# A change to a kernel

A Trainium2 kernel in raw Bass. Each change is traced through the code before it is run; then its result is given, and at the end why.

## The inputs

From the reference program:

~~~python
D_MODEL = 1024
BATCH = 1
SEQ = 256
DEPTH = 1
D_MIX = 512
N_BRANCH = 3
GLA_HEADS = 4
GLA_DK = 64
GLA_DV = 128
GLA_RANK = 16
GLA_TAU = 16.0
GLA_CHUNK = 64
POOL_WINDOWS = (2, 4, 8, 16)
POOL_GROUPS = 4
POOL_GC = D_MIX // POOL_GROUPS
MOBA_HEADS = 8
MOBA_DH = D_MIX // MOBA_HEADS
MOBA_BLOCK = 256
MOBA_TOPK = 3
MOBA_QBLOCK = 128
D_FF = -(-8 * D_MODEL // (3 * 256)) * 256
EPS = 1e-6
NEG = -1e30
IN_SIZES = (GLA_HEADS * GLA_DK, GLA_HEADS * GLA_DK, GLA_HEADS * GLA_DV, GLA_RANK,
            GLA_HEADS * GLA_DV, D_MIX, D_MIX, D_MIX, D_MIX, N_BRANCH * D_MODEL)
D_IN = sum(IN_SIZES)
CHUNK = 64
NEG_BIG = -1e30
HG_HEADS = 8
HG_DK = 128
HG_DV = 128
HG_QK = HG_HEADS * HG_DK
HG_W = HG_HEADS * HG_DV
ML_HEADS = 4
ML_DQK = 128
ML_DV = 256
ML_CONV = 4
ML_QK = ML_HEADS * ML_DQK
ML_W = ML_HEADS * ML_DV
MB_HEADS = 16
MB_P = 64
MB_GROUPS = 4
MB_N = 128
MB_CONV = 4
MB_W = MB_HEADS * MB_P
MB_CONV_DIM = MB_W + 2 * MB_GROUPS * MB_N
D_FF_2 = 2816
FFN_CONV = 3
def setup_inputs(seed=0):
    out = dict(first_inputs(seed))
    for name, value in second_inputs(seed + 1).items():
        if name != "x":
            out[name + "_2"] = value
    return out
def setup_inputs(seed=0):
    import zlib
    import numpy as np
    out = dict(_drawn_inputs(seed))
    spreads = {}
    factors = {'hg_norm_g_2': 7.161,
     'ml_conv_b_2': 8.0,
     'ml_norm_g_2': 7.109,
     'mb_conv_b_2': 6.664,
     'mb_d_2': 4.949,
     'mb_norm_g_2': 3.735,
     'ffn_conv_b_2': 6.475,
     'norm2_g_2': 5.228}
    for name, (base, spread) in spreads.items():
        noise = np.random.default_rng([zlib.crc32(name.encode()), seed]).standard_normal(out[name].shape)
        drawn = base * np.exp(spread * noise) if base else spread * noise
        out[name] = jnp.asarray(drawn.astype(out[name].dtype))
    for name, factor in factors.items():
        out[name] = (out[name] * factor).astype(out[name].dtype)
    return out
~~~

## The kernel

This version passes the check below. Parts that the changes do not touch are left out, as marked.

~~~python
import concourse.bass as bass
from concourse import mybir
from contextlib import ExitStack
import numpy as np
F32 = mybir.dt.float32
F32R = mybir.dt.float32r
I32 = mybir.dt.int32
ACT = mybir.ActivationFunctionType
ALU = mybir.AluOpType
AX = mybir.AxisListType
T = 256
D = 1024
KT = D // 128
FF = 2816
FT = FF // 128
PW = 2048
EPS = 1e-6
NEG = -1e30
RING = 3
LEVELS = [128, 64, 32, 16, 8, 4, 2, 1]
GQ, GK, GR, GV = 0, 2, 4, 8
MQ, MK, MV = 12, 16, 20
PU, GATE1 = 24, 28
HQ, HFG, HI, HG, HK = 0, 8, 16, 24, 48
LQ, LK, LV, LO = 32, 36, 40, 24
XS, XB, XC, XZ = 0, 8, 12, 16
GATE2 = [32, 40, 32]
SQ = 40
POST_GAIN = {1: 32, 3: 32, 6: 12}
MASKS = 52
ROWS_W = 48
OUT = 0
POOL_TILES = 53
PAIRS1 = (
    [("B", "copy", GQ, 0.125)] + [("B", "copy", GK, 1.0)]
    + [("B", "copy", GR + 2 * j, 1.0) for j in range(2)]
    + [("A", "copyA", GV + j, 2) for j in range(2)]
    + [("B", "copy", MQ + 2 * j, 0.125) for j in range(2)]
    + [("B", "copy", MK + 2 * j, 1.0) for j in range(2)]
    + [("A", "copyA", MV + j, 2) for j in range(2)]
    + [("B", "copy", PU + 2 * j, 1.0) for j in range(2)]
    + [("B", "tanh", GATE1 + 2 * j, 0.5) for j in range(12)]
    + [("BR1", "mix1", j, 0) for j in range(6)]
    + [("T", "none", j, 0) for j in range(4)]
)
_order = "xoxoxoxxoxxx"
SSD_ORDER = [(what, _order[:n].count(what)) for n, what in enumerate(_order)]
LAST_O = _order.rindex("o")
PAIRS2 = (
    [("B", "copy", at + 2 * j, 1.0) for half in ((0, 1), (2, 3)) for at in (HFG, HQ) for j in half]
    + [("A", "copyA", at + j, 4) if at == HI else ("B", "copy", at + 2 * j, 1.0)
       for half in ((0, 1), (2, 3)) for at in (HI, HG) for j in half]
    + [("B", "conv", LQ + 2 * j, 2 * j) for j in range(4)]
    + [("A", "copyA", LV + j, 4) for j in range(4)]
    + [("B", "conv", XS + 2 * j, 8 + 2 * j) if what == "x" else ("B", "tanh", LO + 2 * j, 0.5) for what, j in SSD_ORDER]
    + [("B", "copy", XZ + 2 * j, 1.0) for j in range(4)]
    + [("B", "tanh", GATE2[0] + 2 * j, 0.5) for j in range(4)]
    + [("Y0", "mix2", j, 0) for j in range(4)]
    + [("B", "tanh", GATE2[1] + 2 * j, 0.5) for j in range(4)]
    + [("Y1", "mix2", j, 1) for j in range(4)]
    + [("B", "tanh", GATE2[2] + 2 * j, 0.5) for j in range(4)]
    + [("Y0", "mix2", j, 2) for j in range(4)]
    + [("T", "none", j, 0) for j in range(4)]
)
N1, N2, NF = len(PAIRS1), len(PAIRS2), FT + FT // 2
FFN1 = N1
BLK2 = N1 + NF
FFN2 = BLK2 + N2
NPAIRS = FFN2 + NF
PAIR = dict(enumerate(PAIRS1)) | {BLK2 + n: s for n, s in enumerate(PAIRS2)}
W_GLA, W_MOBA, W_BRANCH, W_OUT = (6, 8), (14, 12), (26, 6), (32, 4)
W_START = (0, 6)
W_HGRN, W_MLSTM, W_SSD, W_BRANCH2, W_OUT2 = (
    (BLK2 + first, n) for first, n in ((0, 24), (24, 16), (40, 20), (60, 4), (64, 4)))
Y0_READ = W_SSD[0] + 8
def taken(p):
    who = {"copy": "act_taken", "tanh": "act_taken", "copyA": "act_taken", "none": None}.get(PAIR[p][1], "dve_taken")
    act = ("copy", "tanh", "copyA")
    return who, sum((PAIR[x][1] in act) == (who == "act_taken") for x in PAIR if x <= p and PAIR[x][1] != "none")
COLS = {}
_n = 0
for _name, _k in (("norm_mix_pre", KT), ("norm_ffn_pre", KT),
                  ("gla_b_g", 2), ("gla_norm", 1), ("pool_scale", 4), ("norm1_g", KT), ("hg_norm", 1),
                  ("ml_norm", 2), ("mb_d", KT), ("mb_norm", KT), ("norm2_g", KT),
                  ("conv_b", 24), ("conv_w", 96), ("ffn_conv_b", 44), ("ffn_conv_w", 132)):
    COLS[_name] = _n
    _n += _k
NCOLS = _n
CIDENT, CLEVEL = 0, 128
CPAST = CLEVEL + 6 * 32
CHEAD, CINV = CPAST + 384, CPAST + 415
CSEL = CINV + 64
NCONST = CSEL + 20
def constants():
    c = np.zeros((128, NCONST), np.float32)
    s, t = np.arange(128)[:, None], np.arange(128)[None, :]
    c[:, CIDENT:CIDENT + 128] = np.eye(128)
    f, e = s % 32, t[:, 0:32]
    c[:, CLEVEL:CLEVEL + 32] = f == e
    for n, half in enumerate(LEVELS[3:]):
        same = (f // (2 * half)) == (e // (2 * half))
        c[:, CLEVEL + (n + 1) * 32:CLEVEL + (n + 2) * 32] = same & (f % (2 * half) < half) & (e % (2 * half) >= half)
    past = np.arange(256)[None, :]
    c[:, CPAST:CPAST + 128] = np.where(t <= s, t, NEG)
    c[:, CPAST + 128:CPAST + 384] = np.where(past <= s + 128, past, NEG)
    c[:, CHEAD + 15] = 1.0
    for g, w in enumerate((2, 4, 8, 16)):
        c[:, CINV + 16 * g:CINV + 16 * g + 16] = 1.0 / np.minimum(np.arange(16) + 1, w)
    for n in range(20):
        row, half = (n, 64 + n) if n < 16 else (32 + n - 16, 96 + n - 16)
        c[[row, half], CSEL + n] = 1.0
    return c
def causal_mask():
    s, t = np.arange(128)[:, None], np.arange(128)[None, :]
    return np.where(s <= t, 0.0, NEG).astype(np.float32)
def build(nc, *arrays):
    with ExitStack() as ctx:
        program(nc, ctx, *arrays)
def program(nc, ctx, stream, xt, cols, consts, masks, g1w, g2w, poolw, rows_w, rows, gains, out):
    def sb(name, shape, dt=F32):
        return ctx.enter_context(nc.sbuf_tensor(name, shape, dt))
    sems = {}
    def S(name):
        if name not in sems:
            sems[name] = ctx.enter_context(nc.semaphore(name))
        return sems[name]
    raw = sb("raw", [128, RING, PW])
    whi = sb("whi", [128, RING, PW], F32R)
    wlo = sb("wlo", [128, RING, PW], F32R)
    X = sb("X", [128, 2, D])
    HF = sb("HF", [128, KT, T])
    XH = sb("XH", [128, KT, T], F32R)
    XL = sb("XL", [128, KT, T], F32R)
    y_at = nc.sbuf_base
    Y = sb("Y", [128, 32, T], F32R)
    U = nc.alloc_sbuf_tensor_at("U", [128, 16, T], F32, offset=y_at + 16 * T * 4)
    P = sb("P", [128, POOL_TILES, T])
    C = sb("C", [128, NCONST])
    CR = sb("CR", [128, 276], F32R)
    PC = sb("PC", [128, NCOLS])
    G1W = sb("G1W", [128, KT * 16])
    RW = sb("RW", [68, 8])
    SC = sb("SC", [128, 128])
    R = sb("R", [36, 7 * T])
    RF = sb("RF", [128, 384], F32R)
    SM = R[0:16, 0:3 * T]
    LR = R[32:36, 0:6 * T].rearrange("p (a t) -> p a t", a=6)
    DR = R[0:16, 3 * T:7 * T].rearrange("p (a t) -> p a t", a=4)
    G2W, PLW = U[0:16, 4:5, :].rearrange("p a t -> p (a t)"), U[:, 6:8, :].rearrange("p a t -> p (a t)")
    pp = [ctx.enter_context(nc.psum_tensor(f"pp{i}", [128, 512], F32)) for i in range(RING)]
    pm = ctx.enter_context(nc.psum_tensor("pm", [128, 5 * 512], F32))
    arrived = [S(f"weights_arrived{i}") for i in range(RING)]
    hi_ready, lo_ready, pair_done = (S(n) for n in ("hi_ready", "lo_ready", "pair_done"))
    conv_started = S("conv_started")
    ident = C[:, CIDENT:CIDENT + 128]
    def col(name, i=0):
        return PC[:, COLS[name] + i:COLS[name] + i + 1]
    CHUNKS = [(0, 0), (0, 1), (1, 0), (1, 1)]
    def scaled(h, c):
        return P[:, OUT + 4 * h + 2 * c:OUT + 4 * h + 2 * c + 2, :].rearrange("p a t -> p (a t)")
    def chunk(h, c):
        return X[:, h, c * 512:c * 512 + 512]
    block = ctx.enter_context(nc.Block())
    @block.sync
    def _(sp):
        def load(p, slot):
            src = stream[p] if isinstance(p, int) else stream[bass.ds(p, 1), :, :].rearrange("a p n -> p (a n)")
            sp.dma_start(raw[:, slot, :], src).then_inc(arrived[slot], 16)
# ... lines 169 to 190 left out
    def bank(n):
        return pm[:, n * 512:(n + 1) * 512]
    def split_hi(act, p, slot, turn):
        act.wait_ge(arrived[slot], turn * 16 + 16)
        if not isinstance(p, int) or p >= RING:
            act.wait_ge(pair_done, p - (RING - 1))
        act.activation(whi[:, slot, :], raw[:, slot, :], ACT.Copy).then_inc(hi_ready, 1)
    def split_lo(dve, p, slot):
        dve.wait_ge(hi_ready, p + 1)
        if not isinstance(p, int) or p >= RING:
            dve.wait_ge(pair_done, p - (RING - 1))
        dve.tensor_tensor(wlo[:, slot, :], raw[:, slot, :], whi[:, slot, :].bitcast(F32), ALU.subtract).then_inc(lo_ready, 1)
    def three_passes(pe, dst, lhs, rhs, first, last, **kw):
        for n, (a, b) in enumerate(((lhs[0], rhs[0]), (lhs[0], rhs[1]), (lhs[1], rhs[0]))):
            done = pe.matmul(dst, a, b, start=first and n == 0, stop=last and n == 2, **kw)
        return done
    def first_pair(pe, slot, rewrite):
        for need, passes in (("x_hi", ((whi, XH), (wlo, XH))), ("x_lo", ((whi, XL),))):
            for k in range(KT):
                if k % 2 == 0:
                    pe.wait_ge(S(need), 4 * rewrite + k // 2 + 1)
                for half in range(2):
                    at = k * 256 + half * 128
                    for w, x in passes:
                        done = pe.matmul(pp[slot][:, half * 256:half * 256 + 256], w[:, slot, at:at + 128], x[:, k, :],
                                         start=need == "x_hi" and k == 0 and half == 0 and w is whi,
                                         stop=need == "x_lo" and k == KT - 1, skip_group_check=True)
        done.then_inc(pair_done, 1)
# ... lines 219 to 252 left out
    def out_pair(pe, p, slot, n, rewrite):
        kh, c = divmod(n, 2)
        pe.wait_ge(lo_ready, p + 1)
        if n == 1:
            last = max(x for x in PAIR if x < p - 1)
            who, count = taken(last)
            pe.wait_ge(S(who), count)
# ... lines 260 to 268 left out
        done.then_inc(pair_done, 1)
    def token_passes(pe, dst, slot, k, h, at, first, last):
        t = slice(h * 128, h * 128 + 128)
        pe.matmul(dst, XH[:, k, t], whi[:, slot, at:at + 512], start=first, stop=False, skip_group_check=True)
        pe.matmul(dst, XH[:, k, t], wlo[:, slot, at:at + 512], start=False, stop=False, skip_group_check=True)
        return pe.matmul(dst, XL[:, k, t], whi[:, slot, at:at + 512], start=False, stop=last, skip_group_check=True)
    def evac_act(act, p, spec):
# ... lines 276 to 279 left out
        if kind == "copy":
            act.activation(P[:, at:at + 2, :], ps[:, :].rearrange("p (a t) -> p a t", a=2), ACT.Copy,
                           scale=arg).then_inc(S("act_taken"), 1)
        elif kind == "tanh":
            act.activation(P[:, at:at + 2, :], ps[:, :].rearrange("p (a t) -> p a t", a=2), ACT.Tanh,
                           scale=arg).then_inc(S("act_taken"), 1)
        elif kind == "copyA":
            act.activation(P[:, at:at + arg + 1:arg, :], ps[:, :].rearrange("p (a t) -> p a t", a=2),
                           ACT.Copy).then_inc(S("act_taken"), 1)
        elif kind == "conv":
            for h in range(2):
# ... lines 291 to 293 left out
    def evac_dve(dve, p, spec):
# ... lines 295 to 328 left out
        elif kind == "mix1":
# ... lines 330 to 341 left out
            for g, (m, br) in enumerate(groups):
                if g == 3:
                    dve.wait_ge(*own)
                if br:
# ... lines 346 to 348 left out
                    else:
                        link(dve, i)
    def wait_evac(eng, p, of=("act_taken", "dve_taken")):
        found = {}
        for x in PAIR:
            if x <= p and taken(x)[0]:
                who, n = taken(x)
                found[who] = n
        for who, n in found.items():
            if who in of:
                eng.wait_ge(S(who), n)
    chains = {}
    def mark(eng, ins):
        name = "chain_" + chains["names"][id(eng)]
        chains[name] = chains.get(name, 0) + 1
        ins.then_inc(S(name), 1)
        return chains[name]
    def settled(eng, n):
        eng.wait_ge(S("chain_" + chains["names"][id(eng)]), n)
    def link(eng, ins):
        settled(eng, mark(eng, ins))
    class Stream:
        def __init__(self, eng, who):
            self.eng, self.who, self.p = eng, who, 0
            chains.setdefault("names", {})[id(eng)] = who
        def start(self):
            for p in range(2):
                if self.who == "act":
                    split_hi(self.eng, p, p, 0)
                elif self.who == "dve":
                    split_lo(self.eng, p, p)
        def ahead(self, p):
            if p + 2 < NPAIRS:
                if self.who == "act":
                    split_hi(self.eng, p + 2, (p + 2) % RING, (p + 2) // RING)
                elif self.who == "dve":
                    split_lo(self.eng, p + 2, (p + 2) % RING)
        def evac(self, p):
            if p in PAIR:
                if self.who == "act":
                    evac_act(self.eng, p, PAIR[p])
                elif self.who == "dve":
                    evac_dve(self.eng, p, PAIR[p])
        def go(self, n=1):
            for _ in range(n):
                p = self.p
                if p >= self.stop:
                    return
                if self.who == "pe" and PAIR[p][0] == "T":
                    out_pair(self.eng, p, p % RING, PAIR[p][2], self.rewrite)
                elif self.who == "pe":
                    if p - RING in PAIR:
                        who, n = taken(p - RING)
                        self.eng.wait_ge(S(who), n)
                    pair_matmuls(self.eng, p, p % RING, PAIR[p][0], self.rewrite)
                    self.rewrite = None
                else:
                    self.ahead(p)
                    if p > self.first:
                        self.evac(p - 1)
                self.p += 1
        def window(self, first, n, rewrite=None):
            assert self.p == first, (self.p, first)
            self.first, self.stop, self.rewrite = first, first + n, rewrite
        def finish(self):
            self.go(self.stop - self.p)
            if self.who != "pe":
                self.evac(self.stop - 1)
    def acc(h, c):
        return bank(3 + h - 2 * c)
    ORDER_OUT = [(0, 0), (1, 0), (0, 1), (1, 1)]
    ORDER_DOWN = CHUNKS
    def wait_acc(eng, use, n):
        last = (FFN1, BLK2, FFN2, NPAIRS)[use]
        if use in (0, 2):
            if n % 2:
                eng.wait_ge(pair_done, last if n == 3 else last - 1)
            else:
                eng.wait_ge(S("acc_done"), (0, 2, 5, 7)[use] + n // 2 + 1)
        elif n == 3:
            eng.wait_ge(pair_done, last)
        else:
            eng.wait_ge(S("acc_done"), (0, 2, 5, 7)[use] + n + 1)
    def stat(n, i):
        at = 88 + 10 * (n % 3) + i
        return SC[:, at:at + 1]
# ... lines 435 to 454 left out
    def norm_bias(dve, n, h, i):
        dve.wait_ge(S("norm_partial"), 4 * n + i + 1)
        dve.tensor_scalar(stat(n, 4 + h), stat(n, 2 * h), 1.0 / D, EPS, ALU.mult, ALU.add).then_inc(S("norm_bias"), 1)
    def norm_scale(dve, n, h):
        dve.wait_ge(S("norm_rms"), 2 * n + h + 1)
        link(dve, dve.reciprocal(stat(n, 8 + h), stat(n, 6 + h)))
# ... lines 461 to 475 left out
    def add_dve(dve, use):
        for i, (h, c) in enumerate(CHUNKS):
            wait_acc(dve, use, (ORDER_OUT if use in (0, 2) else ORDER_DOWN).index((h, c)))
            dve.tensor_tensor(chunk(h, c), chunk(h, c), acc(h, c), ALU.add).then_inc(S("x_updated"), 1)
    def scale_dve(dve, n):
        for h in range(2):
            norm_bias(dve, n, h, 2 * h)
            norm_scale(dve, n, h)
            for c in range(2):
                dve.tensor_scalar(scaled(h, c), chunk(h, c), stat(n, 8 + h), None, ALU.mult).then_inc(S("x_scaled"), 1)
    def turn_lo(dve, n, gain):
        for k in range(0, KT, 2):
            dve.wait_ge(S("x_hi"), 4 * rewrites[n] + k // 2 + 1)
            for j in range(k, k + 2):
                i = dve.scalar_tensor_tensor(XL[:, j, :], turned(j), col(gain, j), XH[:, j, :].bitcast(F32), ALU.mult, ALU.subtract)
            i.then_inc(S("x_lo"), 1)
    def keep_dve(dve, gain):
        for j in range(KT):
            i = dve.tensor_scalar(HF[:, j, :], turned(j), col(gain, j), None, ALU.mult)
        i.then_inc(S("h_kept"), 1)
    def turned(j):
        return bank(1 + j // 2)[:, (j % 2) * 256:(j % 2) * 256 + 256]
    def turn_pe(pe, r):
        for h in range(2):
            for j in range(KT):
                if j % 4 == 0:
                    pe.wait_ge(S("x_scaled"), 4 * r + 2 * h + j // 4 + 1)
                i = pe.transpose(turned(j)[:, h * 128:h * 128 + 128], scaled(h, j // 4)[:, (j % 4) * 128:(j % 4) * 128 + 128], ident)
                if h == 1 and j % 2:
                    i.then_inc(S("x_turned"), 1)
    def turn_act(act, n, r, gain):
        for j in range(KT):
            if j % 2 == 0:
                act.wait_ge(S("x_turned"), 4 * r + j // 2 + 1)
            i = act.activation(XH[:, j, :], turned(j), ACT.Identity, scale=col(gain, j))
            if j % 2:
                i.then_inc(S("x_hi"), 1)
    def load_sqrt(act):
        link(act, act.activation(SC[:, 123:124], SC[:, 125:126], ACT.Sqrt))
    rewrites = {0: 0, 2: 2, 4: 3, 5: 5}
    mixes = {1: 1, 2: 4}
    def lo_part(dve, base, k, scale=1.0):
        dve.wait_ge(S("x_hi"), base + k // 2 + 1)
        dve.scalar_tensor_tensor(XL[:, k:k + 2, :], HF[:, k:k + 2, :], scale, XH[:, k:k + 2, :].bitcast(F32),
                                 ALU.mult, ALU.subtract).then_inc(S("x_lo"), 1)
    def mix_act(act, b, k):
        act.wait_ge(S(f"mixed_ready{b}"), k + 2 if b == 1 else k // 2 + 1)
        act.activation(XH[:, k:k + 2, :], HF[:, k:k + 2, :], ACT.Copy, scale=0.5).then_inc(S("x_hi"), 1)
    eps1, eps4, one, eps16 = (SC[:, 127:128], SC[:, 126:127], SC[:, 125:126], SC[:, 124:125])
    def token_sum(pe, dst, tile, u, first=True, last=True):
        return pe.matmul(dst, tile[:, u * 128:u * 128 + 128], one, start=first, stop=last, skip_group_check=True)
    def spread_columns(pe, dst, cols):
        for u in range(2):
            i = pe.matmul(dst[:, u * 128:u * 128 + 128], cols[:, u:u + 1].to_broadcast([128, 128]), ident, start=True, stop=True)
        return i
    def words(tile, start, n):
        return P[:, :, :].rearrange("p a t -> p (a t)")[:, tile * T + start:tile * T + start + n]
    def head_of(m, h):
        return C[:, CHEAD + 15 - h:CHEAD + 15 - h + m]
    def row_sel(rows, h, n=128, at=0):
        return C[at:at + rows, CIDENT + at + h:CIDENT + at + h + 1].to_broadcast([rows, n])
    def gated(r):
        if r == 0:
            return dict(nt=2, hp=2, dk=64, q=P[:, GQ:GQ + 2, :], k=P[:, GK:GK + 2, :], b=HF[:, 0:2, :], d=HF[:, 2:4, :],
                        z=(HF[:, 4:6, :], HF[:, 6:8, :]), s=HF[:, 4:6, :], l=HF[:, 2:4, :], A=34, o=GQ, r=GR, v=lambda v, h: words(GV + 2 * v, h * 128, 128),
                        scale=1.0 / 16, y=0, gain="gla_norm")
        h0 = 4 * (r - 1)
        return dict(nt=4, hp=1, dk=128, q=P[:, HQ + h0:HQ + h0 + 4, :], k=P[:, HK:HK + 4, :] if r == 1 else U[:, 6:10, :], b=P[:, HFG + h0:HFG + h0 + 4, :],
                    d=HF[:, 0:4, :], z=(HF[:, 4:8, :], U[:, 10:14, :]), s=HF[:, 4:8, :] if r == 1 else P[:, LQ:LQ + 4, :],
                    l=HF[:, 0:4, :] if r == 1 else P[:, LK:LK + 4, :], A=None, o=HQ + h0, r=HG + h0,
                    v=lambda v, h: words(HI + 4 * v, (h0 + h) * 128, 128), scale=1.0, y=h0, gain="hg_norm")
    def blocks(ap, half):
        return ap.rearrange("p a t -> p (a t)").rearrange("p (n w) -> p n w", w=2 * half)
    def a_words(g, h):
        at = score_slot(g, h) * 384
        return gated_a(g)[:, at:at + 384]
    def score_slot(g, h):
        tile, j = divmod(h, g["hp"])
        return j * 2 + tile if g["hp"] == 2 else h
    def gated_a(g):
        return words(g["A"], 0, 1536) if g["A"] is not None else U[:, 0:6, :].rearrange("p a t -> p (a t)")
    def level_mask(n, dt):
        at = CLEVEL + FINE.index(n) * 32
        m = C[:, at:at + 32]
        return (m.bitcast(dt) if dt != F32 else m).unsqueeze(1).unsqueeze(1).to_broadcast([128, 4, 2, 32])
    def diagonal(r):
        return (P[:, 40, :] if r == 0 else U[:, 14, :]).rearrange("p (h u t) -> p h u t", h=4, u=2)
    def scores(r, n):
        w = 128 if n in (1, 2) else 64
        if r == 0:
            at = 1024 * (n % 2)
            return pm[:, at:at + 1024].rearrange("p (h t) -> p h t", h=4)[:, :, 0:w]
        return bank(n % 4)[:, 0:4 * w].rearrange("p (h t) -> p h t", h=4)
    def fine_scores(r, n):
        return scores(r, n).rearrange("p h (u t) -> p h u t", u=2)
    def spread_diagonal(eng, copy, r, blocks):
        A = gated_a(gated(r)).rearrange("p (h j t) -> p h j t", h=4, j=3)
        for j in blocks:
            at = slice(32 * j, 32 * j + 32)
            copy(A[at, :, 0::2, at], diagonal(r)[at, :, :, :]).then_inc(S("diagonal_spread"), 1)
    LEVEL_SLOTS = ((1, 2, 3, 4, 5, 7), (1, 2, 3, 4, 5, 6, 7), (1, 2, 3, 4, 5, 6))
    VALUES = (W_GLA[0] - 1, BLK2 + 9, BLK2 + 13)
    COPIED, FINE = (1, 2, 3), (0, 4, 5, 6, 7, 8)
    def taken_scores(eng, r, n):
        if n in COPIED:
            eng.wait_ge(S("scores_copied"), 3 * r + COPIED.index(n) + 1)
        else:
            eng.wait_ge(S("scores_masked"), 6 * r + FINE.index(n) + 1)
    def gated_pe(pe, r, st):
        g = gated(r)
        if r == 0:
            pe.wait_ge(S("g1_copied"), 1)
            for t in range(2):
                i = pe.matmul(bank(3)[:, t * 256:t * 256 + 256], G2W[:, t * 128:t * 128 + 128], SM[0:16, 0:256], start=True, stop=True)
            i.then_inc(S("logit_ready"), 1)
        for n in range(9):
            st.go(1 if n in LEVEL_SLOTS[r] or r == n == 0 else 0)
            if n == 0:
                pe.wait_ge(S("gated_inputs_ready"), r + 1)
            else:
                pe.wait_ge(S("gated_z_ready"), 2 * (8 * r + n))
            ahead = 2 if r == 0 else 4
            if n >= ahead:
                taken_scores(pe, r, n - ahead)
            if n == 3 and r:
                pe.wait_ge(S("gated_y_ready"), r)
            lhs, rhs = (g["k"], g["q"]) if n == 0 else (g["z"][(n + 1) % 2],) * 2
            for h in range(4):
                tile, j = divmod(h, g["hp"])
                rows = slice(j * g["dk"], (j + 1) * g["dk"])
                slot = score_slot(g, h)
                if n == 1:
                    i = pe.matmul(scores(r, 1)[:, slot, :], lhs[rows, tile, 0:128],
                                  rhs[rows, tile, 128:256], start=True, stop=True)
                    continue
                for u in range(2):
                    at = u * 128
                    if n == 2:
                        i = pe.matmul(fine_scores(r, 2)[0:64, slot, u, :], lhs[rows, tile, at:at + 64],
                                      rhs[rows, tile, at + 64:at + 128], start=True, stop=True)
                        continue
                    for b in ((0, 64) if n == 3 else (0, 32, 64, 96)):
                        t = at + b + (32 if n == 3 else 0)
                        i = pe.matmul(fine_scores(r, n)[b:b + 32, slot, u, :], lhs[rows, tile, at + b:at + b + 32],
                                      rhs[rows, tile, t:t + 32], start=True, stop=True)
            i.then_inc(S("scores_ready"), 1)
        taken_scores(pe, r, 3)
        pe.wait_ge(S("diagonal_spread"), 4 * r + 4)
        wait_evac(pe, VALUES[r])
        for h in range(4):
            o = pm[:, h * 256:h * 256 + 256]
            pe.matmul(o, g["v"](0, h), a_words(g, h)[:, 0:256], start=True, stop=False)
            i = pe.matmul(o[:, 128:256], g["v"](1, h), a_words(g, h)[:, 256:384], start=False, stop=True)
        i.then_inc(S("gated_o_ready"), 1)
        st.go(1)
        pe.wait_ge(S("gated_squares"), r + 1)
        for h in range(4):
            for u in range(2):
                i = token_sum(pe, bank(2)[:, 2 * h + u:2 * h + u + 1], HF[:, 4 + h, :], u)
        i.then_inc(S("gated_sums"), 1)
        st.go(1)
        pe.wait_ge(S("gated_rsqrt"), r + 1)
        for h in range(4):
            i = spread_columns(pe, bank(3 + h // 2)[:, (h % 2) * 256:(h % 2) * 256 + 256], SC[:, 80 + 2 * h:82 + 2 * h])
        i.then_inc(S("gated_norm_spread"), 1)
    def gated_logits_act(act):
        act.wait_ge(S("logit_ready"), 1)
        for t in range(2):
            act.activation(HF[:, 2 + t, :], bank(3)[:, t * 256:t * 256 + 256], ACT.Identity, bias=col("gla_b_g", t))\
               .then_inc(S("gate_logits"), 1)
    def gated_tanh_act(act, r):
        g = gated(r)
        act.activation(g["s"], g["q"], ACT.Tanh, scale=0.5).then_inc(S("hg_tanh"), 1)
        act.activation(g["k"], g["b"], ACT.Tanh, scale=0.5).then_inc(S("hg_tanh"), 1)
    def gated_log_act(act, r):
        z = gated(r)["s"]
        act.wait_ge(S("gate_abs"), r + 1)
        link(act, act.activation(z, z, ACT.Exp))
        act.activation(z, z, ACT.Ln, bias=one).then_inc(S("gate_log"), 1)
    def gated_act(act, r, st):
        def exponentials(n, r=r):
            g = gated(r)
            act.wait_ge(S("gated_diff_ready"), 8 * r + n + 1)
            if n >= 2:
                act.wait_ge(S("scores_ready"), 9 * r + n)
            half = LEVELS[n]
            d, z = blocks(g["d"], half), blocks(g["z"][n % 2], half)
            act.activation(z[:, :, half:], d[:, :, half:], ACT.Exp, scale=g["scale"]).then_inc(S("gated_exp"), 1)
            act.activation(z[:, :, :half], d[:, :, :half], ACT.Exp, scale=-g["scale"]).then_inc(S("gated_exp"), 1)
        g = gated(r)
        A = gated_a(g).rearrange("p (h j t) -> p h j t", h=4, j=3)
        def copy_scores(n):
            act.wait_ge(S("scores_ready"), 9 * r + n + 1)
            act.wait_ge(S("scores_cleared"), 1 if r == 0 else 2)
            if n == 1:
                i = act.activation(A[:, :, 1, :], scores(r, 1), ACT.Copy)
            elif n == 2:
                i = act.activation(A[0:64, :, 0::2, 64:128], fine_scores(r, 2)[0:64, :, :, :], ACT.Copy)
            else:
                for at in (0, 64):
                    i = act.activation(A[at:at + 32, :, 0::2, at + 32:at + 64], fine_scores(r, 3)[at:at + 32, :, :, :], ACT.Copy)
            i.then_inc(S("scores_copied"), 1)
        for n in range(8):
# ... lines 679 to 682 left out
            if r == 1 and n == 2:
                wait_evac(act, BLK2 + 7)
                gated_tanh_act(act, 2)
            if r == 1 and n == 4:
                gated_log_act(act, 2)
            st.go(1 if n + 1 in LEVEL_SLOTS[r] else 0)
        act.wait_ge(S("gated_exp"), 2 * (8 * r + 8))
        act.activation(GD(g), P[:, g["r"]:g["r"] + 4, :], ACT.Tanh, scale=0.5).then_inc(S("gated_r_tanh"), 1)
# ... lines 691 to 706 left out
    def GD(g):
        return HF[:, 0:4, :]
    def gated_logits(g, r):
        return HF[:, 2:4, :] if r == 0 else g["b"]
    def gated_gates_dve(dve, r):
        g = gated(r)
        z, logits = g["s"], gated_logits(g, r)
        if r == 0:
            dve.wait_ge(S("gate_logits"), 2)
        else:
            dve.wait_ge(S("hg_tanh"), 2 * r - 1)
            link(dve, dve.scalar_tensor_tensor(g["q"], z, 1.0, g["q"], ALU.add, ALU.mult))
            dve.wait_ge(S("hg_tanh"), 2 * r)
            link(dve, dve.tensor_scalar(g["k"], g["k"], -0.25, 0.25, ALU.mult, ALU.add))
        dve.scalar_tensor_tensor(z, logits, -1.0, logits, ALU.mult, ALU.min).then_inc(S("gate_abs"), 1)
# ... lines 722 to 734 left out
    def gated_dve(dve, r, st):
        g = gated(r)
        def take(n):
            dve.wait_ge(S("scores_ready"), 9 * r + n + 1)
            if n == 0:
                if r:
                    dve.wait_ge(S("diagonal_spread"), 4 * r)
                i = dve.tensor_tensor(diagonal(r), fine_scores(r, n), level_mask(n, F32), ALU.mult)
            else:
                i = dve.copy_predicated(diagonal(r), level_mask(n, I32), fine_scores(r, n))
            i.then_inc(S("scores_masked"), 1)
            taken_scores(dve, r, n)
        def y_low(r):
            g = gated(r)
            o = P[:, g["o"]:g["o"] + 4, :]
            dve.wait_ge(S("gated_y_hi"), r + 1)
            dve.tensor_tensor(Y[:, 8 + g["y"]:12 + g["y"], :], o, Y[:, g["y"]:g["y"] + 4, :].bitcast(F32), ALU.subtract)\
               .then_inc(S("gated_y_done"), 1)
        def differences(n, g=g):
            half = LEVELS[n]
            b, d = blocks(g["b"], half), blocks(g["d"], half)
            dve.tensor_tensor(d, b, b[:, :, half - 1:half].to_broadcast(list(b.shape)), ALU.subtract).then_inc(S("gated_diff_ready"), 1)
        if r < 2:
            differences(0)
        for n in range(8):
# ... lines 760 to 770 left out
            if r == 1 and n == 3:
                wait_evac(dve, BLK2 + 7)
                gated_gates_dve(dve, 2)
            if r == 1 and n in (5, 6):
                gated_decay_dve(dve, 2, (slice(0, 2), slice(2, 4))[n - 5])
            st.go(1 if n + 1 in LEVEL_SLOTS[r] else 0)
        take(8)
        dve.wait_ge(S("scores_cleared"), 1 if r == 0 else 2)
# ... lines 779 to 794 left out
    def head_rows(h):
        return slice(64 * (h % 2), 64 * (h % 2) + 64), h // 2
    def probs(h):
        return HF[:, :, :].rearrange("p a t -> p (a t)")[:, (h % 2) * 384:(h % 2) * 384 + 384]
    def turned_probs(h):
        return words(4, (h % 2) * 384, 384)
# ... lines 801 to 872 left out
    def moba_dve(dve, st):
        st.go(1)
        for n in range(10):
            if n < 8:
# ... lines 877 to 883 left out
                for u in range(2):
                    at = slice(0, 128) if u == 0 else slice(128, 384)
                    dve.tensor_reduce(SC[:, 72 + 2 * n + u:73 + 2 * n + u], p[:, at], AX.X, ALU.max, negate=True)\
                       .then_inc(S("moba_max"), 1)
            st.go(1)
# ... lines 889 to 939 left out
    def rows_dve(dve, st):
# ... lines 941 to 946 left out
        link(dve, dve.tensor_tensor_scan(LR[:, 1, :], one[32:36].to_broadcast([4, 256]), LR[:, 4, :], 0.0, ALU.mult, ALU.add))
        link(dve, dve.tensor_tensor(LR[:, 2, :], LR[:, 0, :], LR[:, 1, :], ALU.subtract))
        link(dve, dve.memset(LR[:, 0, :], 0.0))
        link(dve, dve.tensor_tensor_scan(LR[:, 3, :], LR[:, 2, :], LR[:, 0, :], 0.0, ALU.max, ALU.add))
        link(dve, dve.tensor_tensor(LR[:, 5, :], LR[:, 1, :], LR[:, 3, :], ALU.add))
        link(dve, dve.tensor_scalar(LR[:, 3, :], LR[:, 3, :], -1.0, None, ALU.mult))
        link(dve, dve.scalar_tensor_tensor(DR[:, 0, :], DR[:, 0, :], 0.0, DR[:, 3, :], ALU.max, ALU.add))
        link(dve, dve.tensor_scalar(DR[:, 3, :], DR[:, 0, :], RW[0:16, 4:5], -1.0, ALU.mult, ALU.mult))
        dve.tensor_tensor_scan(DR[:, 1, :], one[0:16].to_broadcast([16, 256]), DR[:, 3, :], 0.0, ALU.mult, ALU.add).then_inc(S("rows_ready"), 1)
        dve.wait_ge(S("rows_ready"), 1)
        st.go(1)
        for n, ((hi, lo), src) in enumerate(SPREADS):
            for u, (to, frm) in enumerate(SPREAD_COLUMNS):
                dve.wait_ge(S("spread_hi"), 2 * n + u + 1)
                dve.tensor_tensor(RF[lo, to], src[:, frm], RF[hi, to].bitcast(F32), ALU.subtract).then_inc(S("spread_lo"), 1)
    SPREADS = (((slice(32, 36), slice(96, 100)), LR[:, 3, :]), ((slice(0, 16), slice(64, 80)), DR[:, 1, :]))
    SPREAD_COLUMNS = ((slice(0, 256), slice(0, 256)), (slice(256, 384), slice(128, 256)))
    def spread_row(pe, dst, n, last):
        sel = CR[:, 256 + n:257 + n].to_broadcast([128, 128])
        return pe.matmul(dst[:, 0:384], sel, RF[:, :], start=True, stop=last, skip_group_check=True)
    EW = 16
    def mlstm_pe(pe, st):
        for h in range(5):
            if h < 4:
                if h == 0:
                    pe.wait_ge(S("lm_silu"), 2)
                    pe.wait_ge(S("columns_copied"), 2)
                    pe.wait_ge(S("spread_lo"), 4)
                else:
                    pe.wait_ge(S("lm_w"), 2 * h)
                q, k = P[:, LQ + h, :], P[:, LK + h, :]
                pe.matmul(bank(0)[:, 0:256], k[:, 0:128], q, start=True, stop=True)
                pe.matmul(bank(0)[:, 256:384], k[:, 128:256], q[:, 128:256], start=True, stop=True)
                spread_row(pe, bank(1), 16 + h, False)
                for at in (0, 256):
                    i = pe.matmul(bank(1)[:, at:at + 128], CR[:, 0:128], CR[:, 128:256], start=False, stop=at == 256, skip_group_check=True)
                i.then_inc(S("lm_scores"), 1)
                st.go(1)
            if h:
                n = h - 1
                w = words(EW, 768 + (n % 2) * 384, 384)
                pe.wait_ge(S("lm_w"), 2 * n + 2)
                if n >= 2:
                    pe.wait_ge(S("lm_h_copied"), 2 * (n - 1))
                token_sum(pe, bank(2)[:, n:n + 1], w[:, 0:256], 0)
                token_sum(pe, bank(2)[:, 4 + n:5 + n], w[:, 0:256], 1, last=False)
                token_sum(pe, bank(2)[:, 4 + n:5 + n], w[:, 256:384], 0, first=False)
                for j in range(2):
                    o = bank(3 + n % 2)[:, j * 256:j * 256 + 256]
                    at = n * 256 + j * 128
                    pe.matmul(o, words(LV, at, 128), w[:, 0:256], start=True, stop=False)
                    i = pe.matmul(o[:, 128:256], words(LV + 4, at, 128), w[:, 256:384], start=False, stop=True)
                i.then_inc(S("lm_h"), 1)
                st.go(1)
                pe.wait_ge(S("lm_h_copied"), 2 * n + 2)
                for u in range(2):
                    for j in range(2):
                        i = token_sum(pe, bank(2)[:, 8 + 4 * u + n:9 + 4 * u + n], P[:, EW + 6 + j, :], u, j == 0, j == 1)
                i.then_inc(S("lm_sums"), 1)
        st.go(1)
        pe.wait_ge(S("lm_comb"), 1)
        for h in range(4):
            i = spread_columns(pe, pm[:, h * 256:h * 256 + 256], SC[:, 104 + h:109 + h:4])
        i.then_inc(S("lm_spread"), 1)
    def mlstm_act(act, st):
        for b in range(2):
            if b == 0:
                act.wait_ge(S("gated_y_done"), 3)
            act.activation(HF[:, 4 * b:4 * b + 4, :], P[:, LQ + 4 * b:LQ + 4 * b + 4, :], ACT.Tanh, scale=0.5).then_inc(S("lm_tanh"), 1)
        for h in range(4):
            st.go(1)
            e = words(EW, (h % 2) * 384, 384)
            act.wait_ge(S("lm_scores"), h + 1)
            if h >= 2:
                act.wait_ge(S("lm_w"), 2 * (h - 1))
            for v in range(2):
                at = slice(0, 256) if v == 0 else slice(256, 384)
                act.activation(e[:, at], bank(1)[:, at], ACT.Exp, bias=SC[:, v * 4 + h:v * 4 + h + 1]).then_inc(S("lm_exp"), 1)
            st.go(1)
            act.wait_ge(S("lm_h"), h + 1)
            if h == 0:
                act.wait_ge(S("lm_silu"), 2)
            else:
                act.wait_ge(S("lm_sums"), h)
            o = bank(3 + h % 2).rearrange("p (a t) -> p a t", a=2)
            act.activation(HF[:, 2 * h:2 * h + 2, :], o, ACT.Copy).then_inc(S("lm_h_copied"), 1)
            act.activation(P[:, EW + 6:EW + 8, :], o, ACT.Square).then_inc(S("lm_h_copied"), 1)
        load_sqrt(act)
        act.wait_ge(S("lm_ms"), 1)
        act.activation(SC[:, 96:104], SC[:, 96:104], ACT.Sqrt, bias=eps4, scale=4.0 / 256).then_inc(S("lm_rms"), 1)
        st.go(W_MLSTM[0] + LAST_O + 2 - st.p)
        for b in range(2):
            act.wait_ge(S("lm_y"), b + 1)
            act.activation(Y[:, 16 + 4 * b:20 + 4 * b, :], HF[:, 4 * b:4 * b + 4, :], ACT.Copy).then_inc(S("lm_y_hi"), 1)
            st.go(1)
    def mlstm_dve(dve, st):
        for b in range(2):
            dve.wait_ge(S("lm_tanh"), b + 1)
            x = P[:, LQ + 4 * b:LQ + 4 * b + 4, :]
            dve.scalar_tensor_tensor(x, HF[:, 4 * b:4 * b + 4, :], 1.0, x, ALU.add, ALU.mult).then_inc(S("lm_silu"), 1)
        for h in range(4):
            st.go(1)
            e, w = words(EW, (h % 2) * 384, 384), words(EW, 768 + (h % 2) * 384, 384)
            if h >= 2:
                dve.wait_ge(S("lm_h"), h - 1)
            for v in range(2):
                at = slice(0, 256) if v == 0 else slice(256, 384)
                dve.wait_ge(S("lm_exp"), 2 * h + v + 1)
                dve.scalar_tensor_tensor(w[:, at], bank(0)[:, at], 0.25 * 128 ** -0.5, e[:, at], ALU.mult, ALU.mult).then_inc(S("lm_w"), 1)
            st.go(1)
        dve.wait_ge(S("lm_sums"), 4)
        dve.wait_ge(S("exp_minus_m"), 1)
        a, b, c = SC[:, 88:96], SC[:, 96:104], SC[:, 104:112]
        link(dve, dve.tensor_copy(a, bank(2)[:, 0:8]))
        link(dve, dve.scalar_tensor_tensor(a, a, -1.0, a, ALU.mult, ALU.max))
        link(dve, dve.tensor_tensor(a, a, SC[:, 112:120], ALU.max))
        link(dve, dve.reciprocal(a, a))
        link(dve, dve.tensor_tensor(b, bank(2)[:, 8:16], a, ALU.mult))
        dve.tensor_tensor(b, b, a, ALU.mult).then_inc(S("lm_ms"), 1)
        dve.wait_ge(S("lm_rms"), 1)
        link(dve, dve.reciprocal(c, b))
        dve.tensor_tensor(c, c, a, ALU.mult).then_inc(S("lm_comb"), 1)
        st.go(1)
        dve.wait_ge(S("lm_spread"), 1)
        wait_evac(dve, W_MLSTM[0] + LAST_O, ("act_taken",))
        for h in range(4):
            for j in range(2):
                t = HF[:, 2 * h + j, :]
                link(dve, dve.scalar_tensor_tensor(t, t, col("ml_norm", j), pm[:, h * 256:h * 256 + 256], ALU.mult, ALU.mult))
            if h % 2:
                b = h // 2
                t = HF[:, 4 * b:4 * b + 4, :]
                dve.scalar_tensor_tensor(t, P[:, LO + 4 * b:LO + 4 * b + 4, :], 1.0, t, ALU.add, ALU.mult).then_inc(S("lm_y"), 1)
                if b == 0:
                    st.go(1)
        st.go(1)
        for b in range(2):
            dve.wait_ge(S("lm_y_hi"), b + 1)
            dve.tensor_tensor(Y[:, 24 + 4 * b:28 + 4 * b, :], HF[:, 4 * b:4 * b + 4, :], Y[:, 16 + 4 * b:20 + 4 * b, :].bitcast(F32),
                              ALU.subtract).then_inc(S("lm_y_done"), 1)
    TMP, CB, MW = 24, 48, 8
    def cb_words(g):
        return words(CB, g * 384, 384) if g < 3 else words(MW, 1536, 384)
    def decayed(h):
        return words(MW, (h % 4) * 384, 384)
    def ssd_pe(pe, st):
        pe.wait_ge(S("mb_silu"), 4)
        for g in range(4):
            if g >= 2:
                pe.wait_ge(S("mb_cb"), g - 1)
            b = bank(g % 2)
            pe.matmul(b[:, 0:256], P[:, XB + g, 0:128], P[:, XC + g, :], start=True, stop=True)
            pe.matmul(b[:, 256:384], P[:, XB + g, 128:256], P[:, XC + g, 128:256], start=True, stop=True).then_inc(S("mb_bc"), 1)
        for n in range(4):
            v, q = divmod(n, 2)
            if n >= 2:
                pe.wait_ge(S("mb_xt"), n - 1)
            for j in range(4):
                i = pe.transpose(bank(2 + n % 2)[:, j * 128:j * 128 + 128], P[:, XS + 4 * q + j, v * 128:v * 128 + 128], ident)
            i.then_inc(S("mb_xtp"), 1)
        pe.wait_ge(S("mb_xt"), 4)
        pe.wait_ge(S("mb_cb"), 4)
        for h in range(17):
            if h < 16:
                if h >= 2:
                    pe.wait_ge(S("mb_relu"), h - 1)
                spread_row(pe, bank(h % 2), h, True).then_inc(S("mb_decay"), 1)
                st.go(1)
            if h and h % 2 == 0:
                pair = h // 2 - 1
                pe.wait_ge(S("mb_w"), 2 * h)
                if pair >= 2:
                    pe.wait_ge(S("mb_y"), pair - 1)
                for v in range(2):
                    for n in (h - 2, h - 1):
                        o = bank(2 + pair % 2)[64 * (n % 2):64 * (n % 2) + 64, 128 * v:256]
                        i = pe.matmul(o, words(TMP + 4 * v, n * 64, 64), decayed(n)[:, 256 * v:256 + 128 * v],
                                      start=v == 0, stop=v == 1)
                i.then_inc(S("mb_o"), 1)
        for t in range(8):
            if t % 4 == 0:
                pe.wait_ge(S("mb_squares"), t // 4 + 1)
            i = pe.matmul(bank(4)[0:4, 0:256], head_of(4, t // 2), P[:, TMP + t, :], start=t == 0, stop=t == 7)
        i.then_inc(S("mb_sums"), 1)
        st.go(1)
        pe.wait_ge(S("mb_rsqrt"), 1)
        for g in range(4):
            i = pe.matmul(pm[:, g * 256:g * 256 + 256], row_sel(4, g), SM[0:4, 256:512], start=True, stop=True)
        i.then_inc(S("mb_spread"), 1)
    def ssd_act(act, st):
        for n, at in enumerate((XB, XS, XZ)):
            if n == 0:
                act.wait_ge(S("lm_y_done"), 2)
            else:
                act.wait_ge(S("mb_silu"), 2 * n)
            for b in range(2):
                act.activation(P[:, TMP + 4 * b:TMP + 4 * b + 4, :], P[:, at + 4 * b:at + 4 * b + 4, :], ACT.Tanh, scale=0.5).then_inc(S("mb_tanh"), 1)
        for g in range(4):
            act.wait_ge(S("mb_bc"), g + 1)
            act.activation(cb_words(g), bank(g % 2)[:, 0:384], ACT.Copy, scale=0.25).then_inc(S("mb_cb"), 1)
        act.wait_ge(S("mb_silu"), 6)
        for n in range(4):
            v, q = divmod(n, 2)
            act.wait_ge(S("mb_xtp"), n + 1)
            act.activation(words(TMP, v * 1024 + q * 512, 512), bank(2 + n % 2), ACT.Copy).then_inc(S("mb_xt"), 1)
        for h in range(16):
            e = decayed(h)
            act.wait_ge(S("mb_decay"), h + 1)
            if h >= 4:
                act.wait_ge(S("mb_o"), h // 2 - 1)
            for v in range(2):
                at = slice(0, 256) if v == 0 else slice(256, 384)
                i = act.activation(e[:, at], bank(h % 2)[:, at], ACT.Relu, bias=SC[:, 8 + v * 16 + h:9 + v * 16 + h], scale=-1.0)
            i.then_inc(S("mb_relu"), 1)
            act.wait_ge(S("mb_relu"), h + 1)
# ... lines 1162 to 1237 left out
    def down_pe(pe, b, p, slot, j, parity):
        pe.wait_ge(lo_ready, p + 1)
        first = isinstance(j, int) and j == 0
        last = isinstance(j, int) and j == FT // 2 - 1
        if last:
# ... lines 1243 to 1251 left out
        for kk in range(2):
            pe.wait_ge(S("hidden_ready"), 2 * j + (FT * b + 1 + kk))
            for h, c in ORDER_DOWN:
                done = hidden_passes(pe, acc(h, c), slot, 2 * parity + kk, h, kk * 1024 + c * 512, first and kk == 0, False)
        done.then_inc(pair_done, 1)
    def hidden_passes(pe, dst, slot, y, h, at, first, last):
        t = slice(h * 128, h * 128 + 128)
        pe.matmul(dst, Y[:, y, t], whi[:, slot, at:at + 512], start=first, stop=False, skip_group_check=True)
        pe.matmul(dst, Y[:, y, t], wlo[:, slot, at:at + 512], start=False, stop=False, skip_group_check=True)
        return pe.matmul(dst, Y[:, 4 + y, t], whi[:, slot, at:at + 512], start=False, stop=last, skip_group_check=True)
# ... lines 1262 to 1280 left out
    def temps(par):
        return [P[:, 16 + 4 * par + n, :] for n in range(4)]
    def fcol(name, k):
        return PC[:, COLS[name] + k:COLS[name] + k + 1] if isinstance(k, int) else PC[:, bass.ds(k + COLS[name], 1)]
# ... lines 1285 to 1336 left out
        def turn(n, g=None, late=None):
            at = f + n + 2
            turn_fn(eng, b, f + n, at % RING, at // RING if at < NPAIRS and n < 32 else None,
                    None if g is None else (g, (f + n - 1) % RING, g % 4), None if late is None else (late, late % 4))
# ... lines 1341 to 1357 left out
    def _(pe):
        st = Stream(pe, "pe")
# ... lines 1360 to 1389 left out
        turn_pe(pe, 2)
        st.p = BLK2
        st.window(*W_HGRN, 3)
        st.go(1)
# ... lines 1394 to 1400 left out
        st.finish()
        st.window(*W_MLSTM)
        st.go(1)
        wait_evac(pe, W_MLSTM[0] - 1)
        mlstm_pe(pe, st)
        st.finish()
# ... lines 1407 to 1421 left out
    def _(act):
        st = Stream(act, "act")
# ... lines 1424 to 1471 left out
        turn_act(act, 4, 2, "norm1_g")
        split_hi(act, BLK2 + 1, (BLK2 + 1) % RING, (BLK2 + 1) // RING)
        st.p = BLK2
        st.window(*W_HGRN)
        st.go(2)
        rows_act(act, st)
        st.go(BLK2 + 5 - st.p)
        wait_evac(act, BLK2 + 3)
        gated_tanh_act(act, 1)
        st.go(1)
# ... lines 1482 to 1485 left out
        st.finish()
        st.window(*W_MLSTM)
        wait_evac(act, W_MLSTM[0] - 1)
        mlstm_act(act, st)
        st.finish()
# ... lines 1491 to 1512 left out
    def _(dve):
        st = Stream(dve, "dve")
# ... lines 1515 to 1560 left out
        turn_lo(dve, 4, "norm1_g")
        split_lo(dve, BLK2 + 1, (BLK2 + 1) % RING)
        keep_dve(dve, "norm1_g")
        st.p = BLK2
        st.window(*W_HGRN)
        dve.wait_ge(S("loaded_RW"), 16)
# ... lines 1567 to 1569 left out
        dve.memset(gated_a(gated(1)), 0.0).then_inc(S("scores_cleared"), 1)
        st.go(BLK2 + 5 - st.p)
        wait_evac(dve, BLK2 + 3)
        gated_gates_dve(dve, 1)
        st.go(1)
# ... lines 1575 to 1578 left out
        st.finish()
        st.window(*W_MLSTM)
        wait_evac(dve, W_MLSTM[0] - 1)
        mlstm_dve(dve, st)
        st.finish()
# ... lines 1584 to 1611 left out
def pair_columns(w, cols):
    return w[:, cols].reshape(KT, 128, 256).transpose(1, 0, 2).reshape(128, PW)
# ... lines 1614 to 1616 left out
    def put(a):
        nonlocal n
        s[n] = a
        n += 1
    def span(w, start, width):
        for c in range(start, start + width, 256):
            put(pair_columns(w, slice(c, c + 256)))
    def tokens(w):
        for kh in range(2):
            for c in range(2):
                put(w[kh * 512:kh * 512 + 512, c * 512:c * 512 + 512].reshape(4, 128, 512).transpose(1, 0, 2).reshape(128, PW))
# ... lines 1628 to 1638 left out
        def one(g):
            put(np.concatenate([gate[:, g * 128:g * 128 + 128].reshape(KT, 128, 128),
                                up[:, g * 128:g * 128 + 128].reshape(KT, 128, 128)], 2).transpose(1, 0, 2).reshape(128, PW))
        def two(j):
            put(down[j * 256:j * 256 + 256].reshape(2, 128, 1024).transpose(1, 0, 2).reshape(128, PW))
# ... lines 1644 to 1666 left out
def channel_columns(i):
    def cols(v):
        return np.asarray(v).reshape(-1, 128).T
    parts = [cols(i[k][0]) for k in ("norm_mix_pre", "norm_ffn_pre", "gla_b_g", "gla_norm",
                                     "pool_scale", "norm1_g_2", "hg_norm_g_2", "ml_norm_g_2")]
    parts += [cols(np.repeat(i["mb_d_2"][0], 64)), cols(i["mb_norm_g_2"][0]), cols(i["norm2_g_2"][0])]
    parts += [cols(np.concatenate([i["ml_conv_b_2"][0], i["mb_conv_b_2"][0]]))]
    parts += [cols(np.concatenate([i["ml_conv_w_2"][0][k], i["mb_conv_w_2"][0][k]])) for k in range(4)]
    parts += [cols(i["ffn_conv_b_2"][0])] + [cols(i["ffn_conv_w_2"][0][k]) for k in range(3)]
    return np.ascontiguousarray(np.concatenate(parts, 1))
def kernel(**inputs):
# ... lines 1678 to 1680 left out
    def small(w):
        return np.ascontiguousarray(w.reshape(KT, 128, -1).transpose(1, 0, 2).reshape(128, -1))
# ... lines 1683 to 1702 left out
    aps = [nc.dram_tensor(k, a.shape, F32, kind="ExternalInput").ap() for k, a in arrays.items()]
    out = nc.dram_tensor("out", (128, 2, D), F32, kind="ExternalOutput").ap()
# ... lines 1705 to 1708 left out
~~~

## The check

Each version is built for the chip and then run in the instruction-level simulator with its race detector on. The run must end, and the outputs must be finite and agree with the reference within bounds. A version can fail by a data race, a semaphore race, a deadlock, NaN or inf, wrong values, a read of memory that it has not written, or a refusal by the build. The simulator fills memory that was never written with NaN and refuses most reads of bytes that still belong to an earlier tile.

## Change 1, to the kernel above

~~~diff
--- before.py
+++ after.py
@@ -43,7 +43,7 @@
     + [("BR1", "mix1", j, 0) for j in range(6)]
     + [("T", "none", j, 0) for j in range(4)]
 )
-_order = "xoxoxoxxoxxx"
+_order = "ooxxoxxoxxxx"
 SSD_ORDER = [(what, _order[:n].count(what)) for n, what in enumerate(_order)]
 LAST_O = _order.rindex("o")
 PAIRS2 = (
@@ -71,7 +71,8 @@
 W_GLA, W_MOBA, W_BRANCH, W_OUT = (6, 8), (14, 12), (26, 6), (32, 4)
 W_START = (0, 6)
 W_HGRN, W_MLSTM, W_SSD, W_BRANCH2, W_OUT2 = (
-    (BLK2 + first, n) for first, n in ((0, 24), (24, 16), (40, 20), (60, 4), (64, 4)))
+    (BLK2 + first, n) for first, n in ((0, 27), (27, 13), (40, 20), (60, 4), (64, 4)))
+LAST_O_SLOT = BLK2 + 24 + LAST_O
 Y0_READ = W_SSD[0] + 8
 def taken(p):
     who = {"copy": "act_taken", "tanh": "act_taken", "copyA": "act_taken", "none": None}.get(PAIR[p][1], "dve_taken")
@@ -573,7 +574,7 @@
         for j in blocks:
             at = slice(32 * j, 32 * j + 32)
             copy(A[at, :, 0::2, at], diagonal(r)[at, :, :, :]).then_inc(S("diagonal_spread"), 1)
-    LEVEL_SLOTS = ((1, 2, 3, 4, 5, 7), (1, 2, 3, 4, 5, 6, 7), (1, 2, 3, 4, 5, 6))
+    LEVEL_SLOTS = ((1, 2, 3, 4, 5, 7), (1, 2, 3, 4, 5, 6, 7, 8), (1, 2, 3, 4, 5, 6, 7, 8))
     VALUES = (W_GLA[0] - 1, BLK2 + 9, BLK2 + 13)
     COPIED, FINE = (1, 2, 3), (0, 4, 5, 6, 7, 8)
     def taken_scores(eng, r, n):
@@ -1034,7 +1035,7 @@
         load_sqrt(act)
         act.wait_ge(S("lm_ms"), 1)
         act.activation(SC[:, 96:104], SC[:, 96:104], ACT.Sqrt, bias=eps4, scale=4.0 / 256).then_inc(S("lm_rms"), 1)
-        st.go(W_MLSTM[0] + LAST_O + 2 - st.p)
+        st.go(LAST_O_SLOT + 2 - st.p)
         for b in range(2):
             act.wait_ge(S("lm_y"), b + 1)
             act.activation(Y[:, 16 + 4 * b:20 + 4 * b, :], HF[:, 4 * b:4 * b + 4, :], ACT.Copy).then_inc(S("lm_y_hi"), 1)
@@ -1068,7 +1069,7 @@
         dve.tensor_tensor(c, c, a, ALU.mult).then_inc(S("lm_comb"), 1)
         st.go(1)
         dve.wait_ge(S("lm_spread"), 1)
-        wait_evac(dve, W_MLSTM[0] + LAST_O, ("act_taken",))
+        wait_evac(dve, LAST_O_SLOT, ("act_taken",))
         for h in range(4):
             for j in range(2):
                 t = HF[:, 2 * h + j, :]
~~~

### Trace

1. Hunks in order.
 - `_order` goes from "xoxoxoxxoxxx" to "ooxxoxxoxxxx": pairs BLK2+24..35, their P tiles (LO 24..31, XS and up 0..15), and `LAST_O`.
 - `W_HGRN` (0,24)→(0,27) and `W_MLSTM` (24,16)→(27,13); new `LAST_O_SLOT = BLK2 + 24 + LAST_O`.
 - `LEVEL_SLOTS[1]` gains 8; `LEVEL_SLOTS[2]` gains 7 and 8: more `st.go` calls on PE, ACT and DVE.
 - `mlstm_act`: `st.go` count now uses `LAST_O_SLOT`.
 - `mlstm_dve`: `wait_evac` now uses `LAST_O_SLOT`.

2. Order. "o" stands at 0, 1, 4, 7, so `LAST_O` = 7 and `LAST_O_SLOT` = BLK2+31. Below, pair numbers are relative to BLK2. Pair 24 writes tiles 24,25 (LO), pair 25 tiles 26,27, pair 26 is a conv into tiles 0,1. There are still four "o" and eight "x", so every LO and X tile is written once.

3. Are tiles 24..27 and 0,1 still live in the HGRN window? Round 1 uses `r=HG+0`, tiles 24..27, and `o=HQ+0`, tiles 0..3. Round 2 uses tiles 28..31 and 4..7. Round 1 adds 8 level slots and 2 tail slots on PE; round 2 the same, 20 in all. To end at 27, round 1 starts at 7, which also fits `wait_evac(act, BLK2 + 7)` at n == 2: ACT's go at p=8 evacuates 7 at n=1. Then pairs 24 and 25 are evacuated at p=25 and 26, in round 2's tail, and 26 in `finish`. Round 1's tiles are by then a round old. The tails of `gated_act` and `gated_dve` are left out, so their exact last reads are not shown; nothing printed contradicts the placement.

4. Do the extra level slots stall? ACT and DVE test `n + 1 in LEVEL_SLOTS[r]` for n up to 7, so 8 is reached; PE tests n up to 8. All three advance alike. PE pair 14 at n=8 of round 1 needs `lo_ready` from DVE's go at p=12 and the evacuation of pair 11, also at p=12. Both come earlier. Closed on the printed lines; the loop bodies of `gated_act` and `gated_dve` are partly left out.

5. The mLSTM window begins at p=27 on every engine, and `wait_evac(..., W_MLSTM[0] - 1)` waits for 26, evacuated by `finish` before. PE: `st.go(1)` runs 27; then h=0 runs 28, h=1 29 and 30, h=2 31 and 32, h=3 33 and 34, h=4 35. `lm_sums` reaches 4 after that; the next go runs 36. PE 36 needs `lo_ready` for 36 (DVE go at 34) and pair 33 taken (go at 34). Both are in the DVE and ACT loops below.

6. ACT in the loop makes two gos for each of four h: p=27,28 first, 31,32 for h=2, 33,34 last. It leaves with st.p=35. `ahead(34)` did `split_hi` of 36, so `hi_ready` stands at BLK2+37.

7. Next is `st.go(LAST_O_SLOT + 2 - st.p)`: 33 − 35 = −2. `for _ in range(n)` runs no trips. Before the change it was 24+8+2−32 = 2 trips, p=32 and 33, which split pairs 34 and 35. Does the loss matter for evacuation? Pair 31 was evacuated at p=32, so LO is complete, and DVE's `wait_evac(dve, LAST_O_SLOT, ("act_taken",))` is met. That suspicion closes; the splits remain.

8. DVE likewise makes eight gos, p=27..34, and leaves with st.p=35. After `lm_comb` it does `st.go(1)` at p=35: `ahead(35)` calls `split_lo` of 37, whose first line is `dve.wait_ge(hi_ready, p + 1)`, hence BLK2+38. Has ACT issued `split_hi` of 37? That belongs to ACT's go at p=35. ACT's next gos are inside `for b in range(2)`, each after `act.wait_ge(S("lm_y"), b + 1)`.

9. Who raises `lm_y` to 1? Only `dve.scalar_tensor_tensor(...).then_inc(S("lm_y"), 1)` at h=1, which stands after DVE's `st.go(1)` and after `lm_spread`. DVE therefore waits for `hi_ready` BLK2+38 while ACT waits for `lm_y` 1, which follows that wait in DVE's own stream. Could another increment lift `hi_ready`? Each `split_hi` adds one, and the absolute waits of p+1 fit one split per pair. ACT's queue is strict FIFO by the Trainium skill, so its later split cannot move ahead of the `lm_y` wait. The cycle holds whatever the timing.

10. In the earlier code DVE's go at p=32 needed `split_hi` of 34 and its go at 33 needed 35; the two extra ACT gos supplied both. The new window position removed them, which explains why that count mattered beyond the LO tiles.

11. Ranking: the ACT and DVE cycle of step 9 is certain on every schedule. The tile reuse of step 3 showed no fault. The forecast is a deadlock in the mLSTM part, after `lm_comb`, with DVE held at `hi_ready` and ACT at `lm_y`.

Verdict before the run: it deadlocks (chance of passing: 3 in 100).

### Result

The version deadlocked.

~~~text
DeadlockException: Deadlock detected!
simulate(): machine quiescent with 6 timeline(s) still parked — deadlock:
  Core 0: DVE waits for ACT, ACT waits for DVE.
  The program has branches, so an instruction said to be still to come may never run.
  Core 0: DVE is stuck at I-10515 (EventSemaphore, just before kernel.py:203): hi_ready (Sem103) is 106 and must be >= 107. ACT I-8698 (Activation, kernel.py:198) would add 1, but comes 2 instructions after I-8695, where ACT is stuck; 45 more instructions would add to it.
  Core 0: ACT is stuck at I-8695 (Activation, kernel.py:1041): lm_y (Sem220) is 0 and must be >= 1. DVE I-10540 (TensorScalarPtr, kernel.py:1080) would add 1, but comes 14 instructions after I-10515, where DVE is stuck; 1 more instruction would add to it.
  Core 0: PL is stuck at I-11280 (EventSemaphore): barrier_Pool_Activation_PE_DVE_SP_gather (Sem96) is 0 and must be >= 4. SP I-11277 (Drain, just after kernel.py:190) would add 1, but comes 13 instructions after I-11284, where SP is stuck; 3 more instructions would add to it.
  Core 0: PE is stuck at I-5456 (EventSemaphore, just before kernel.py:206): dve_taken (Sem149) is 16 and must be >= 17. DVE I-10527 (TensorScalarPtr, kernel.py:308) would add 1, but comes 7 instructions after I-10515, where DVE is stuck; 13 more instructions would add to it.
  Core 0: SP is stuck at I-11284 (FusedRegOps, just before kernel.py:169): lo_ready (Sem104) is 106 and must be >= 107. DVE I-10516 (TensorTensor, kernel.py:203) would add 1, but comes 1 instruction after I-10515, where DVE is stuck; 45 more instructions would add to it.
~~~

## Trying a fix

Steps 8 and 9 found this cycle. `hi_ready` 106 against 107 is DVE's `split_lo` of BLK2+37; ACT's `split_hi` would follow its wait for `lm_y` 1. Step 7's count of −2 must become one slot, p=35, before that wait.

~~~diff
--- before.py
+++ after.py
@@ -1036,5 +1036,5 @@
         act.wait_ge(S("lm_ms"), 1)
         act.activation(SC[:, 96:104], SC[:, 96:104], ACT.Sqrt, bias=eps4, scale=4.0 / 256).then_inc(S("lm_rms"), 1)
-        st.go(LAST_O_SLOT + 2 - st.p)
+        st.go(1)
         for b in range(2):
             act.wait_ge(S("lm_y"), b + 1)
~~~

ACT's slot at BLK2+35 splits pair 37 and evacuates 34, matching DVE's one slot before `lm_y`; LO pair 31 is already evacuated. Later slots 36 and 37 fall between or after the same `lm_y` marks on both engines. The remaining risk is in left-out convolution waits, or a race over tiles moved by the new order that the deadlock hid. Chance of passing: 87 in 100.

The patched version passed the check.

The run confirms that ACT's slot at 35 ends the cycle, and it shows none of the feared waits or races; the patched version was not run on a chip. It cures the fault and keeps the new order, window and level slots. "must become one slot" is too strict: the printed lines require at least one. The fixed count gives up the tie to `LAST_O_SLOT`: with `LAST_O` = 11, `wait_evac` would need pair 35, evacuated too late.

## Why change 1 failed

The rule that decides it comes from the code: an engine meets its waits in its own program order, so a split that another engine needs must precede any wait which that engine satisfies later. In the first kernel the two trips before the `lm_y` wait protected these lines. A chip would hang as well (not run): the cycle is in the program's own semaphores, and the Trainium skill lists an unsatisfiable set of waits as a cause of hangs.

The trace in hindsight. Steps 7 to 9 decided it, and they hold.

Steps 3 and 4 rested partly on left-out parts of `gated_act` and `gated_dve`. The patched version keeps the new order, window and level slots and passed, which settles those doubts for the simulator. The trace named no second fault, and the run showed none.

To carry over. When a change moves a window's start or reorders its pairs, recompute each `st.go` whose count is a difference from `st.p`: zero or less skips silently. Then check that each split which the other engine needs still precedes any wait which that engine satisfies later.
